# A change to a kernel

A Trainium2 kernel in raw Bass. Each change is traced through the code before it is run; then its result is given, and at the end why.

## The inputs

From the reference program:

~~~python
D_MODEL = 1024
BATCH = 1
SEQ = 256
DEPTH = 2
GRID_W = 64
D_MIX = D_MODEL
D_ATTN = D_MIX // 2
N_HEADS = 8
HEAD_DIM = D_ATTN // N_HEADS
WIN_ROWS = 8
WIN_COLS = 16
D_POOL = D_MIX - D_ATTN
POOL_WINDOWS = (2, 4, 8, 16)
N_POOL_GROUPS = len(POOL_WINDOWS)
POOL_GROUP_DIM = D_POOL // N_POOL_GROUPS
D_IN_PROJ = 3 * D_ATTN + D_POOL
D_FF = 2816
RMS_EPS = 1e-6
NEG_INF = -1e30
kernel_name = "hybrid_natten_pool_macaron_block"
_drawn_inputs = setup_inputs
def setup_inputs(seed: int = 0) -> dict:
    key = jax.random.key(seed)
    ks = jax.random.split(key, 20)
    f32 = jnp.float32
    def nrm(k, shape, fan_in):
        return jax.random.normal(k, shape, f32) * (fan_in ** -0.5)
    def gain(k, shape):
        return 1.0 + 0.05 * jax.random.normal(k, shape, f32)
    return {
        "x": jax.random.normal(ks[0], (BATCH, SEQ, D_MODEL), f32),
        "ffn1_norm": gain(ks[1], (DEPTH, D_MODEL)),
        "ffn1_w_gate": nrm(ks[2], (DEPTH, D_MODEL, D_FF), D_MODEL),
        "ffn1_w_up": nrm(ks[3], (DEPTH, D_MODEL, D_FF), D_MODEL),
        "ffn1_w_down": nrm(ks[4], (DEPTH, D_FF, D_MODEL), D_FF),
        "mix_norm": gain(ks[5], (DEPTH, D_MODEL)),
        "w_in": nrm(ks[6], (DEPTH, D_MODEL, D_IN_PROJ), D_MODEL),
        "rpb": 0.5 * jax.random.normal(ks[7], (DEPTH, N_HEADS, 2 * WIN_ROWS - 1, 2 * WIN_COLS - 1), f32),
        "w_pool": nrm(ks[8], (DEPTH, N_POOL_GROUPS, POOL_GROUP_DIM, POOL_GROUP_DIM), POOL_GROUP_DIM),
        "pool_scale": gain(ks[9], (DEPTH, D_POOL)),
        "w_out": nrm(ks[10], (DEPTH, D_MIX, D_MODEL), D_MIX),
        "ffn2_norm": gain(ks[11], (DEPTH, D_MODEL)),
        "ffn2_w_gate": nrm(ks[12], (DEPTH, D_MODEL, D_FF), D_MODEL),
        "ffn2_w_up": nrm(ks[13], (DEPTH, D_MODEL, D_FF), D_MODEL),
        "ffn2_w_down": nrm(ks[14], (DEPTH, D_FF, D_MODEL), D_FF),
        "final_norm": gain(ks[15], (D_MODEL,)),
    }
def setup_inputs(seed=0):
    import zlib
    import numpy as np
    out = dict(_drawn_inputs(seed))
    spreads = {}
    factors = {}
    for name, (base, spread) in spreads.items():
        noise = np.random.default_rng([zlib.crc32(name.encode()), seed]).standard_normal(out[name].shape)
        drawn = base * np.exp(spread * noise) if base else spread * noise
        out[name] = __import__('jax').numpy.asarray(drawn.astype(out[name].dtype))
    for name, factor in factors.items():
        out[name] = (out[name] * factor).astype(out[name].dtype)
    return out
~~~

## The kernel

This version passes the check below. Parts that the changes do not touch are left out, as marked.

~~~python
from contextlib import ExitStack
import concourse.bass as bass
from concourse import mybir
D_MODEL = 1024
SEQ = 256
DEPTH = 2
GRID_W = 64
N_HEADS = 8
HEAD_DIM = 64
WIN_ROWS = 8
WIN_COLS = 16
D_ATTN = N_HEADS * HEAD_DIM
POOL_WINDOWS = (2, 4, 8, 16)
N_GROUPS = len(POOL_WINDOWS)
POOL_FROM = 128 - max(POOL_WINDOWS) // 2
D_FF = 2816
RMS_EPS = 1e-6
P = 128
TT = SEQ // P
KT = D_MODEL // P
ROWS = SEQ // GRID_W
FC = 256
N_FF_CHUNKS = D_FF // FC
LAST = N_FF_CHUNKS - 1
UNIT = 2048
HALF = UNIT // 2
BANK = 512
SLOTS = 3
DELTAS = ROWS + 2
STAGES = 3
WARM_UP = 8
GATHER_FROM = 2
PAGE_PAD = 480
FF1 = dict(g=(0, 1), d=2, stage=0)
FF2 = dict(g=(2, 0), d=1, stage=2)
MIX_SLOTS = [1, 2, 0, 2, 0, 1, 2, 0, 1, 2, 0, 1]
MIX_LOADS = [0, 1, 2, 5, 3, 4, 6, 7, 8, 9, 10, 11]
def unit_counts():
    count = [0] * SLOTS
    before = []
    for stage in (FF1, None, FF2):
        before.append(tuple(count))
        if stage is None:
            for s in MIX_SLOTS:
                count[s] += 1
        else:
            count[stage["g"][0]] += N_FF_CHUNKS + 1
            count[stage["g"][1]] += N_FF_CHUNKS
            count[stage["d"]] += N_FF_CHUNKS - 1
    return before, tuple(count)
BEFORE, PER_LAYER = unit_counts()
def mix_before(j):
    before = [b for b in range(j) if MIX_SLOTS[b] == MIX_SLOTS[j]]
    return before[-1] if before else None
def trunk(nc, x, ffn1_norm, ffn1_w_gate, ffn1_w_up, ffn1_w_down, mix_norm, w_in, rpb, w_pool,
          pool_scale, w_out, ffn2_norm, ffn2_w_gate, ffn2_w_up, ffn2_w_down, final_norm,
# ... lines 57 to 59 left out
    ACT = mybir.ActivationFunctionType
    ALU = mybir.AluOpType
    ctx = ExitStack()
    with ctx:
        def sb(name, shape, dt=F32):
            return ctx.enter_context(nc.sbuf_tensor(name, shape, dt))
        def sem(name):
            return ctx.enter_context(nc.semaphore(name))
# ... lines 68 to 71 left out
        xt_hi = sb("xt_hi", [P, TT, KT, P], F32R)
        xt_lo = sb("xt_lo", [P, TT, KT, P], F32R)
# ... lines 74 to 77 left out
        gated = sb("gated", [P, TT, FC])
        resid = sb("resid", [P, TT, D_MODEL])
        normed = sb("normed", [P, TT, D_MODEL])
        z = sb("z", [P, TT, 4, 512])
# ... lines 82 to 87 left out
        w_pool_sb = sb("w_pool_sb", [P, N_GROUPS, P])
        ident = sb("ident", [P, P])
        gain_rows = [sb(f"gain_rows{j}", [DEPTH * KT, P]) for j in range(STAGES)]
        mask = sb("mask", [P, GRID_W])
        gains = sb("gains", [P, STAGES, DEPTH, KT])
        pool_scale_sb = sb("pool_scale_sb", [P, N_GROUPS])
        wait_mark = sb("wait_mark", [P, 1])
# ... lines 95 to 98 left out
        mean_eps = sb("mean_eps", [P, TT])
        eps = sb("eps", [P, 1])
        rstd = sb("rstd", [P, TT, 1])
        rstd_factors = sb("rstd_factors", [P, 2])
        rstd_scaled = sb("rstd_scaled", [P, TT, 2])
        minus_half = sb("minus_half", [P, 1])
        row_max = sb("row_max", [P, N_HEADS, TT])
        neg_max = sb("neg_max", [P, N_HEADS, TT])
        row_sum = sb("row_sum", [P, N_HEADS, TT])
        inv_sum = sb("inv_sum", [P, N_HEADS, TT])
        bias_dram = nc.dram_tensor("bias_scratch", [DEPTH, P, N_HEADS * DELTAS * GRID_W], F32,
                                   kind="Internal").ap()
        ps = ctx.enter_context(nc.psum_tensor("ps", [P, 8, BANK], F32))
        def acc(t, dh):
            return ps[:, 2 + 2 * t + dh, :]
        def diff_t(g):
            return z[:, g // 2, 1, (g % 2) * SEQ:(g % 2 + 1) * SEQ]
        raw_ready = [sem(f"raw_ready{s}") for s in range(SLOTS)]
        hi_ready = [sem(f"hi_ready{s}") for s in range(SLOTS)]
        lo_ready = [sem(f"lo_ready{s}") for s in range(SLOTS)]
        g0_used = sem("g0_used")
        down_used = sem("down_used")
        z_used = sem("z_used")
        w_out_used = sem("w_out_used")
        first_raw = [sem(f"first_raw{q}") for q in range(6)]
        ident_loaded = sem("ident_loaded")
        tables_loaded = sem("tables_loaded")
        x_loaded = [sem(f"x_loaded{t}") for t in range(TT)]
        x_half_loaded = sem("x_half_loaded")
        bias_rows_loaded = sem("bias_rows_loaded")
        gains_loaded = [sem(f"gains_loaded{j}") for j in range(STAGES)]
        gains_t_ready = sem("gains_t_ready")
        gains_stored = sem("gains_stored")
        params_loaded = sem("params_loaded")
        bias_loaded = sem("bias_loaded")
# ... lines 134 to 141 left out
        xt_ready = sem("xt_ready")
        xt_hi_ready = sem("xt_hi_ready")
        xt_lo_ready = sem("xt_lo_ready")
        gu_ready = [sem(f"gu_ready{t}") for t in range(TT)]
# ... lines 146 to 178 left out
        def raw_count(slot, n):
            return 32 * n + 32 if slot == FF1["d"] else 32 * n
        def unit_no(layer, stage, slot, k):
            return layer * PER_LAYER[slot] + (BEFORE[stage][slot] + k)
        def mix_number(layer, j):
            return unit_no(layer, 1, MIX_SLOTS[j], MIX_SLOTS[:j].count(MIX_SLOTS[j]))
        def chunk_no(layer, ff, i):
            return layer * (2 * N_FF_CHUNKS) + ((ff["stage"] // 2) * N_FF_CHUNKS + i)
        def first_unit(layer, ff, a):
            return ff["g"][a], unit_no(layer, ff["stage"], ff["g"][a], 0)
        def gt_no(layer, ff, i):
            return layer * (2 * (N_FF_CHUNKS + 1)) + ((ff["stage"] // 2) * (N_FF_CHUNKS + 1) + i)
        def down_no(layer, ff, i):
            return layer * (2 * LAST) + ((ff["stage"] // 2) * LAST + i)
        block = ctx.enter_context(nc.Block())
        @block.sync
        def _(sp):
            def wait_raw_free(slot, n):
                sp.wait_ge(lo_ready[slot], 4 * n + 1)
            def load_gate_up(layer, ff, weights, i, a):
                slot = ff["g"][a]
                wait_raw_free(slot, unit_no(layer, ff["stage"], slot, i))
                dst = w_raw[slot][:, :].rearrange("p (k m c) -> p k m c", k=4, m=2)
                for m, w in enumerate(weights[:2]):
                    src = w[bass.ds(layer, 1), a * 512:(a + 1) * 512, bass.ds(i * FC, FC)]
                    sp.dma_start(dst[:, :, m, :], src.rearrange("o (k p) c -> p (o k) c", p=P)
                                 ).then_inc(raw_ready[slot], 16)
            def load_down(layer, ff, weights, i, slot, k):
                wait_raw_free(slot, unit_no(layer, ff["stage"], slot, k))
                dst = w_raw[slot][:, :].rearrange("p (k c) -> p k c", k=2)
                for kt in range(2):
                    src = weights[2][bass.ds(layer, 1), bass.ds(i * FC + kt * P, P), :]
                    sp.dma_start(dst[:, kt, :], src.rearrange("o p c -> p (o c)")
                                 ).then_inc(raw_ready[slot], 16)
            def load_first(layer, ff, weights):
                def quarter(a, k0, k1, q):
                    slot = ff["g"][a]
                    dst = w_raw[slot][:, :].rearrange("p (k m c) -> p k m c", k=4, m=2)
                    for m, w in enumerate(weights[:2]):
                        src = w[layer, a * 512 + k0 * P:a * 512 + k1 * P, 0:FC]
                        sp.dma_start(dst[:, k0:k1, m, :], src.rearrange("(k p) c -> p k c", p=P)
                                     ).then_inc(first_raw[q], 16)
                sp.dma_start(resid[:, 0, 0:512], x[0, 0:P, 0:512]).then_inc(x_half_loaded, 16)
                quarter(0, 0, 1, 0)
                sp.dma_start(resid[:, 0, 512:], x[0, 0:P, 512:]).then_inc(x_loaded[0], 16)
                for k in range(1, 4):
                    quarter(0, k, k + 1, k)
                sp.dma_start(resid[:, 1, :], x[0, P:2 * P, :]).then_inc(x_loaded[1], 16)
                quarter(1, 0, 2, 4)
                quarter(1, 2, 4, 5)
            def load_ff(layer, ff, weights, begun=0):
                for i in range(begun, 2):
                    load_gate_up(layer, ff, weights, i, 0)
                    load_gate_up(layer, ff, weights, i, 1)
                load_down(layer, ff, weights, 0, ff["d"], 0)
                with sp.Fori(2, N_FF_CHUNKS) as i:
                    load_gate_up(layer, ff, weights, i, 0)
                    load_gate_up(layer, ff, weights, i, 1)
                    load_down(layer, ff, weights, i - 1, ff["d"], i - 1)
                load_down(layer, ff, weights, LAST, ff["g"][0], N_FF_CHUNKS)
# ... lines 239 to 304 left out
            def load_bias(layer, after):
                pool.wait_ge(g0_used, chunk_no(layer, FF1, after) + 1)
                pool.wait_ge(bias_rows_loaded, 16 * 2 * N_HEADS * (layer + 1))
                pool.dma_start(bias[:, :, :, :].rearrange("p h d c -> p (h d c)"),
                               bias_dram[layer, :, :]).then_inc(bias_loaded, 16)
# ... lines 310 to 331 left out
        def _(act):
            norm_gains = (ffn1_norm, mix_norm, ffn2_norm)
            def load_gain(j):
                act.dma_start(gain_rows[j][:, :], norm_gains[j].rearrange("l (k p) -> (l k) p", p=P)
                              ).then_inc(gains_loaded[j], 16)
            load_gain(0)
            act.dma_start(ident[:, :], identity).then_inc(ident_loaded, 16)
            for j in (1, 2):
                load_gain(j)
            act.wait_ge(eps_ready, 1)
            nc.scalar.activation(table_seed[:, :], eps[:, :], ACT.Silu)
            def load_params(layer):
                act.dma_start(w_pool_sb[:, :, :], w_pool[layer, :, :, :].rearrange("g c d -> c g d")
                              ).then_inc(params_loaded, 16)
                with nc.allow_non_contiguous_dma(reason="512 words, once for each layer"):
                    act.dma_start(pool_scale_sb[:, :],
                                  pool_scale[layer, :].rearrange("(g c) -> c g", c=P)
                                  ).then_inc(params_loaded, 16)
            def load_tables():
                act.dma_start(mask[:, :], col_mask).then_inc(tables_loaded, 16)
                act.dma_start(pool_m[:, :, :, :], pool_matrix.rearrange("(k p) g q -> p k g q", p=P)
                              ).then_inc(tables_loaded, 16)
                act.dma_start(final_gain[:, :],
                              final_norm.rearrange("(o n) -> o n", o=1).to_broadcast([P, D_MODEL])
                              ).then_inc(tables_loaded, 16)
            def split_hi(slot, n, used=None, gains_of=None, halves=(0, 1)):
# ... lines 358 to 361 left out
                for h in halves:
                    if gains_of is None:
                        part = slice(h * HALF, (h + 1) * HALF)
                        nc.scalar.activation(w_hi[slot][:, part], w_raw[slot][:, part], ACT.Copy
                                             ).then_inc(hi_ready[slot], 2)
                        continue
                    for k in range(2 * h, 2 * h + 2):
                        part = slice(k * BANK, (k + 1) * BANK)
                        stage, layer, first = gains_of
                        g = gains[:, stage, layer, first + k:first + k + 1]
                        nc.scalar.activation(w_hi[slot][:, part], w_raw[slot][:, part], ACT.Copy,
                                             scale=g).then_inc(hi_ready[slot], 1)
            def squares(number, t):
                if number == 0:
                    act.wait_ge(x_loaded[t], 16)
                    if t == 0:
                        act.wait_ge(x_half_loaded, 16)
                else:
                    act.wait_ge(resid_ready[t], 2 * number)
                nc.scalar.activation(normed[:, t, :], resid[:, t, :], ACT.Square,
                                     scale=D_MODEL ** -0.5, accum_out=mean_sq[:, t:t + 1]).then_inc(sq_ready[t], 1)
            def store_xt_hi(number, t, h):
                act.wait_ge(xt_ready, number * 4 + (2 * t + h + 1))
                nc.scalar.activation(xt_hi[:, t, 4 * h:4 * h + 4, :], ps[:, 6 + h, :],
                                     ACT.Copy).then_inc(xt_hi_ready, 1)
            def norm(layer, stage, late, late_used):
                number = layer * STAGES + stage
                for h in range(2):
                    store_xt_hi(number, 0, h)
                split_hi(*late, used=late_used, gains_of=(stage, layer, 4))
                squares(number, 0)
                for h in range(2):
                    store_xt_hi(number, 1, h)
                squares(number, 1)
            def first_hi(q, a, k):
                slot = FF1["g"][a]
                part = slice(k * BANK, (k + 1) * BANK)
                act.wait_ge(first_raw[q], 32)
                nc.scalar.activation(w_hi[slot][:, part], w_raw[slot][:, part], ACT.Copy,
                                     scale=gains[:, 0, 0, 4 * a + k:4 * a + k + 1]
                                     ).then_inc(hi_ready[slot], 1)
            def first_norm():
                store_xt_hi(0, 0, 0)
                act.wait_ge(gains_stored, 1)
                for k in range(2):
                    first_hi(k, 0, k)
                store_xt_hi(0, 0, 1)
                for k in range(2, 4):
                    first_hi(k, 0, k)
                for h in range(2):
                    store_xt_hi(0, 1, h)
                squares(0, 0)
                for k in range(4):
                    first_hi(4 + k // 2, 1, k)
                squares(0, 1)
                act.wait_ge(gains_stored, 2)
            def store_gt_hi(layer, ff, i):
                act.wait_ge(gt_ready, gt_no(layer, ff, i) + 1)
                nc.scalar.activation(gt_hi[:, 0, :, :, :], ps[:, 6, :], ACT.Copy
                                     ).then_inc(gt_hi_ready, 1)
            def store_last_gt_hi(layer, ff, t):
                act.wait_ge(gt_ready, gt_no(layer, ff, LAST + t) + 1)
                nc.scalar.activation(gt_hi[:, 1, :, t, :],
                                     ps[:, t, 0:FC].rearrange("p (k q) -> p k q", k=2),
                                     ACT.Copy).then_inc(gt_hi_ready, 1)
            def silu_of(layer, ff, i, t):
                act.wait_ge(gu_ready[t], chunk_no(layer, ff, i) + 1)
                nc.scalar.activation(silu[:, t, :], ps[:, t, 0:FC], ACT.Silu, scale=rstd[:, t, :]
                                     ).then_inc(silu_ready[t], 1)
            def unit_g0(layer, ff, i, gained=True):
                split_hi(ff["g"][0], unit_no(layer, ff["stage"], ff["g"][0], i),
                         used=(g0_used, chunk_no(layer, ff, i)),
                         gains_of=(ff["stage"], layer, 0) if gained else None)
            def unit_g1(layer, ff, i):
                split_hi(ff["g"][1], unit_no(layer, ff["stage"], ff["g"][1], i),
                         gains_of=(ff["stage"], layer, 4))
            def unit_down(layer, ff, i):
                split_hi(ff["d"], unit_no(layer, ff["stage"], ff["d"], i),
                         used=(down_used, down_no(layer, ff, i + 1)))
            def ff_stage(layer, ff, following=None):
                for t in range(TT):
                    act.wait_ge(scaled_ready[t], layer * STAGES + (ff["stage"] + 1))
                silu_of(layer, ff, 0, 0)
                unit_g0(layer, ff, 1)
# ... lines 446 to 467 left out
            def mix_unit(layer, j):
                b = mix_before(j)
                if b is None:
                    used = None
                elif b >= 8:
                    used = (w_out_used, layer * 3 + (b - 7))
                elif b % 2 == 0:
                    used = (z_used, layer * 4 + (b // 2 + 1))
                else:
                    used = (z_ready, layer * 8 + (b + 1))
                split_hi(MIX_SLOTS[j], mix_number(layer, j), used,
                         gains_of=(1, layer, 4 * (j % 2)) if j < 8 else None)
            def store_qp(layer, c, t):
                act.wait_ge(z_ready, layer * 8 + (2 * c + t + 1))
                nc.scalar.activation(z[:, t, c, :], ps[:, t, :], ACT.Copy,
                                     scale=rstd_scaled[:, t, 1:2] if c == 0 else rstd[:, t, :]
                                     ).then_inc(z_qp_stored, 1)
            def exps(layer, h):
                act.wait_ge(max_ready, layer * N_HEADS + (h + 1))
                for t in range(TT):
                    done = nc.scalar.activation(
                        scores[:, h, t, :], scores[:, h, t, :], ACT.Exp,
                        bias=neg_max[:, h, t:t + 1], accum_out=row_sum[:, h, t:t + 1])
                done.then_inc(probs_ready, 1)
            def store_probs_t(layer, h):
                act.wait_ge(probs_t_ready, layer * N_HEADS + (h + 1))
                nc.scalar.activation(scores[:, h, :, :].rearrange("p t c -> p (t c)"),
                                     ps[:, 6 + h % 2, :], ACT.Copy).then_inc(probs_t_stored, 1)
            def mix_stage(layer):
                mix_unit(layer, 2)
                for t in range(TT):
                    act.wait_ge(scaled_ready[t], layer * STAGES + 2)
                store_qp(layer, 0, 0)
                store_qp(layer, 0, 1)
# ... lines 502 to 530 left out
                for g in range(N_GROUPS):
                    act.wait_ge(pooled_ready, layer * 2 + (g // 2 + 1))
                    nc.scalar.activation(
                        xt_hi[:, :, 4 + g, :],
                        ps[:, 4 + g // 2, (g % 2) * SEQ:(g % 2 + 1) * SEQ]
                        .rearrange("p (t q) -> p t q", t=TT),
                        ACT.Copy, scale=pool_scale_sb[:, g:g + 1]).then_inc(pooled_hi_ready, 1)
                mix_unit(layer, 10)
                for b in range(2):
# ... lines 540 to 560 left out
            for h in range(2):
                part = slice(h * BANK, (h + 1) * BANK)
                act.wait_ge(resid_ready[1], 2 * (STAGES * DEPTH - 1) + h + 1)
                nc.scalar.activation(z[:, 1, h, :], resid[:, 1, part], ACT.Square,
                                     scale=D_MODEL ** -0.5, accum_out=half_sq[:, h:h + 1]
                                     ).then_inc(half_sq_ready[h], 1)
            act.wait_ge(rstd_ready[1], STAGES * DEPTH + 1)
            act.wait_ge(gained_ready, 1)
            nc.scalar.activation(normed[:, 1, 0:BANK], z[:, 1, 2, :], ACT.Copy, scale=rstd[:, 1, :]
                                 ).then_inc(out_ready[1][0], 1)
        @block.vector
        def _(dve):
            nc.vector.memset(zeros[:, :].bitcast(F32), 0.0).then_inc(zeros_ready, 1)
            for slot in range(SLOTS):
                nc.vector.memset(seeds[:, slot:slot + 1], 0.0).then_inc(lo_ready[slot], 1)
            def split_lo(slot, n, gains_of=None, halves=(0, 1)):
                for h in halves:
                    if gains_of is None:
                        part = slice(h * HALF, (h + 1) * HALF)
                        dve.wait_ge(hi_ready[slot], 4 * n + (2 * h + 2))
                        nc.vector.tensor_tensor(w_lo[slot][:, part], w_raw[slot][:, part],
                                                w_hi[slot][:, part].bitcast(F32), ALU.subtract
                                                ).then_inc(lo_ready[slot], 2)
                        continue
                    for k in range(2 * h, 2 * h + 2):
                        part = slice(k * BANK, (k + 1) * BANK)
                        dve.wait_ge(hi_ready[slot], 4 * n + (k + 1))
                        stage, layer, first = gains_of
                        g = gains[:, stage, layer, first + k:first + k + 1]
                        nc.vector.scalar_tensor_tensor(
                            w_lo[slot][:, part], w_raw[slot][:, part], g,
                            w_hi[slot][:, part].bitcast(F32), ALU.mult, ALU.subtract
                        ).then_inc(lo_ready[slot], 1)
            def add_to_residual(number, t, h):
                part = slice(h * BANK, (h + 1) * BANK)
                dve.wait_ge(acc_ready[t], 2 * (number - 1) + h + 1)
                nc.vector.tensor_tensor(resid[:, t, part], acc(t, h), resid[:, t, part],
                                        ALU.add).then_inc(resid_ready[t], 1)
            def store_xt_lo(number, t, h):
                dve.wait_ge(xt_hi_ready, number * 4 + (2 * t + h + 1))
                nc.vector.tensor_tensor(
                    xt_lo[:, t, 4 * h:4 * h + 4, :],
                    ps[:, 6 + h, :].rearrange("p (k q) -> p k q", k=4),
                    xt_hi[:, t, 4 * h:4 * h + 4, :].bitcast(F32), ALU.subtract
                ).then_inc(xt_lo_ready, 1)
            def norm(layer, stage, late, early=None):
                number = layer * STAGES + stage
                for h in range(2):
                    add_to_residual(number, 0, h)
                if early:
                    split_lo(*early, gains_of=(stage, layer, 0))
                for h in range(2):
                    store_xt_lo(number, 0, h)
                for h in range(2):
                    add_to_residual(number, 1, h)
                split_lo(*late, gains_of=(stage, layer, 4))
                for h in range(2):
                    store_xt_lo(number, 1, h)
            def first_norm():
                slots = FF1["g"]
                store_xt_lo(0, 0, 0)
                split_lo(slots[0], 0, gains_of=(0, 0, 0), halves=(0,))
                store_xt_lo(0, 0, 1)
                split_lo(slots[0], 0, gains_of=(0, 0, 0), halves=(1,))
                for h in range(2):
                    store_xt_lo(0, 1, h)
                split_lo(slots[1], 0, gains_of=(0, 0, 4))
            def gate(layer, ff, i, t):
                dve.wait_ge(silu_ready[t], chunk_no(layer, ff, i) + 1)
                nc.vector.scalar_tensor_tensor(gated[:, t, :], ps[:, t, FC:2 * FC],
                                               rstd_scaled[:, t, 0:1], silu[:, t, :], ALU.mult, ALU.mult
                                               ).then_inc(gated_ready[t], 1)
            def store_gt_lo(layer, ff, i):
                dve.wait_ge(gt_hi_ready, gt_no(layer, ff, i) + 1)
                nc.vector.tensor_tensor(
                    gt_lo[:, 0, :, :, :].rearrange("p k t q -> p (k t q)"), ps[:, 6, :],
                    gt_hi[:, 0, :, :, :].rearrange("p k t q -> p (k t q)").bitcast(F32),
                    ALU.subtract).then_inc(gt_lo_ready, 1)
            def store_last_gt_lo(layer, ff, t):
                dve.wait_ge(gt_hi_ready, gt_no(layer, ff, LAST + t) + 1)
                nc.vector.tensor_tensor(
                    gt_lo[:, 1, :, t, :], ps[:, t, 0:FC].rearrange("p (k q) -> p k q", k=2),
                    gt_hi[:, 1, :, t, :].bitcast(F32), ALU.subtract).then_inc(gt_lo_ready, 1)
            def unit(layer, ff, slot, k, gains_from=None):
                split_lo(slot, unit_no(layer, ff["stage"], slot, k),
                         gains_of=None if gains_from is None else (ff["stage"], layer, gains_from))
            def ff_stage(layer, ff, following=None):
                g0, g1 = ff["g"]
                for t in range(TT):
                    dve.wait_ge(scaled_ready[t], layer * STAGES + (ff["stage"] + 1))
                gate(layer, ff, 0, 0)
                unit(layer, ff, g0, 1, gains_from=0)
# ... lines 653 to 670 left out
            def mix_unit(layer, j, halves=(0, 1)):
                split_lo(MIX_SLOTS[j], mix_number(layer, j),
                         gains_of=(1, layer, 4 * (j % 2)) if j < 8 else None, halves=halves)
            def store_kv(layer, c, t):
                dve.wait_ge(z_ready, layer * 8 + (2 * c + t + 1))
                nc.vector.tensor_scalar(z[:, t, c, :], ps[:, 2 + t, :], rstd[:, t, :], None,
                                        ALU.mult).then_inc(z_kv_stored, 1)
            def add_bias(layer, h):
                dve.wait_ge(scores_ready, layer * N_HEADS + (h + 1))
                nc.vector.memset(wait_mark[:, :], 0.0)
                for t in range(TT):
                    done = nc.vector.tensor_tensor_reduce(
# ... lines 683 to 690 left out
            def normalise(layer, h):
                dve.wait_ge(probs_ready, layer * N_HEADS + (h + 1))
                nc.vector.reciprocal(inv_sum[:, h, :], row_sum[:, h, :]).then_inc(inv_ready, 1)
                dve.wait_ge(inv_ready, layer * N_HEADS + (h + 1))
                for t in range(TT):
                    done = nc.vector.tensor_scalar(scores[:, h, t, :], scores[:, h, t, :],
                                                   inv_sum[:, h, t:t + 1], None, ALU.mult)
                done.then_inc(normalised_ready, 1)
            def store_diffs(layer, j):
                dve.wait_ge(diff_ready, layer * 2 + (j + 1))
                nc.vector.tensor_copy(z[:, j, 1, :], ps[:, 4 + j, :]).then_inc(diff_stored, 1)
            def mix_stage(layer):
                mix_unit(layer, 2)
# ... lines 704 to 711 left out
                for t in range(TT):
                    dve.wait_ge(scaled_ready[t], layer * STAGES + 2)
                mix_unit(layer, 5)
                store_kv(layer, 1, 0)
# ... lines 716 to 748 left out
                for g in range(N_GROUPS):
                    if g % 2 == 0:
                        dve.wait_ge(pooled_hi_ready, layer * N_GROUPS + (g + 2))
                    nc.vector.scalar_tensor_tensor(
                        xt_lo[:, :, 4 + g, :],
                        ps[:, 4 + g // 2, (g % 2) * SEQ:(g % 2 + 1) * SEQ]
                        .rearrange("p (t q) -> p t q", t=TT),
                        pool_scale_sb[:, g:g + 1], xt_hi[:, :, 4 + g, :].bitcast(F32),
                        ALU.mult, ALU.subtract).then_inc(pooled_lo_ready, 1)
                mix_unit(layer, 10)
                for b in range(2):
                    dve.wait_ge(heads_t_hi_ready, layer * 2 + (b + 1))
                    nc.vector.tensor_tensor(
                        xt_lo[:, :, 2 * b:2 * b + 2, :],
                        ps[:, b, :].rearrange("p (g t q) -> p t g q", g=2, t=TT),
                        xt_hi[:, :, 2 * b:2 * b + 2, :].bitcast(F32), ALU.subtract
                    ).then_inc(heads_t_lo_ready, 1)
                mix_unit(layer, 11)
                unit(layer, FF2, FF2["g"][0], 0, gains_from=0)
            def store_gains(n, first, last):
                dve.wait_ge(gains_t_ready, n)
                nc.vector.tensor_copy(
                    gains[:, first:last, :, :].rearrange("p j l k -> p (j l k)"),
                    ps[:, 4 - n, first * DEPTH * KT:last * DEPTH * KT]).then_inc(gains_stored, 1)
            store_gains(1, 0, 1)
            dve.wait_ge(gains_stored, 1)
            for layer in range(DEPTH):
                if layer == 0:
                    first_norm()
                    store_gains(2, 1, STAGES)
                    dve.wait_ge(gains_stored, 2)
                else:
                    norm(layer, 0, first_unit(layer, FF1, 1), early=first_unit(layer, FF1, 0))
                ff_stage(layer, FF1, following=lambda: mix_unit(layer, 0))
                dve.wait_ge(params_loaded, layer * 32 + 32)
                norm(layer, 1, (MIX_SLOTS[1], mix_number(layer, 1)))
                dve.wait_ge(tables_loaded, 48)
                mix_stage(layer)
                norm(layer, 2, first_unit(layer, FF2, 1))
                ff_stage(layer, FF2)
            last = STAGES * DEPTH
            for h in range(2):
                add_to_residual(last, 0, h)
            dve.wait_ge(rstd_ready[0], last + 1)
            for h in range(2):
                part = slice(h * BANK, (h + 1) * BANK)
                nc.vector.scalar_tensor_tensor(
                    normed[:, 0, part], resid[:, 0, part], rstd[:, 0, :],
                    final_gain[:, part], ALU.mult, ALU.mult).then_inc(out_ready[0][h], 1)
            for h in range(2):
                part = slice(h * BANK, (h + 1) * BANK)
                add_to_residual(last, 1, h)
                dve.wait_ge(resid_ready[1], 2 * (last - 1) + h + 1)
                nc.vector.tensor_tensor(z[:, 1, 2 + h, :], resid[:, 1, part], final_gain[:, part],
                                        ALU.mult).then_inc(gained_ready, 1)
            for h in range(2):
                dve.wait_ge(half_sq_ready[h], 1)
            nc.vector.scalar_tensor_tensor(mean_eps[:, 1:2], half_sq[:, 0:1], eps[:, :],
                                           half_sq[:, 1:2], ALU.add, ALU.add
                                           ).then_inc(tail_mean_ready, 1)
            dve.wait_ge(gained_ready, 2)
            dve.wait_ge(rstd_ready[1], last + 1)
            nc.vector.tensor_scalar(normed[:, 1, BANK:], z[:, 1, 3, :], rstd[:, 1, :], None,
                                    ALU.mult).then_inc(out_ready[1][1], 1)
        @block.tensor
        def _(pe):
            def split_products(outs, hi, lo, w_his, w_los, start, stop):
                for o, wh, wl in zip(outs, w_his, w_los):
                    nc.tensor.matmul(o, hi, wh, start=start, stop=False)
                    nc.tensor.matmul(o, hi, wl, start=False, stop=False)
                for o, wh in zip(outs, w_his):
                    last = nc.tensor.matmul(o, lo, wh, start=False, stop=bool(stop))
                    if stop not in (True, False):
                        last.then_inc(stop, 1)
                return last
            def hi_products(out, hi, w_hi_part, w_lo_part, start):
                nc.tensor.matmul(out, hi, w_hi_part, start=start, stop=False)
                nc.tensor.matmul(out, hi, w_lo_part, start=False, stop=False)
            def wait_split(slot, n, quarters):
                pe.wait_ge(lo_ready[slot], 4 * n + (quarters + 1))
            def project_in(bank, t, slots, numbers, used, before={}, after={}):
                for kt in range(KT):
# ... lines 831 to 842 left out
                    if kt in after:
                        after[kt]()
                return last
            def project_first(bank, slots, numbers, number):
                for a in range(2):
                    slot = slots[a]
                    pe.wait_ge(xt_hi_ready, number * 4 + (a + 1))
                    for k in range(4):
                        wait_split(slot, numbers[a], k + 1)
                        cols = slice(k * BANK, (k + 1) * BANK)
                        hi_products(ps[:, bank, :], xt_hi[:, 0, 4 * a + k, :],
                                    w_hi[slot][:, cols], w_lo[slot][:, cols], a + k == 0)
                    pe.wait_ge(xt_lo_ready, number * 4 + (a + 1))
                    for k in range(4):
                        if (a, k) == (1, 0):
                            transpose_resid(number, 1)
                        last = nc.tensor.matmul(ps[:, bank, :], xt_lo[:, 0, 4 * a + k, :],
                                                w_hi[slot][:, k * BANK:(k + 1) * BANK],
                                                start=False, stop=(a, k) == (1, 3))
                return last
            def into_acc(t, slot, number, kt, hi, lo, wait, start=False, stop=False, parts=(0, 1)):
                if wait:
                    wait_split(slot, number, 2 * kt + 2)
                cols = [slice(kt * HALF + dh * BANK, kt * HALF + (dh + 1) * BANK) for dh in parts]
                return split_products([acc(t, dh) for dh in parts], hi, lo,
                                      [w_hi[slot][:, c] for c in cols],
                                      [w_lo[slot][:, c] for c in cols], start, stop)
            def transpose_resid(number, t):
                for h in range(2):
                    if number == 0:
                        pe.wait_ge(*((x_half_loaded, 16) if (t, h) == (0, 0) else (x_loaded[t], 16)))
                    else:
                        pe.wait_ge(resid_ready[t], number * 2 + (h - 1))
                    if t == 1:
                        pe.wait_ge(xt_lo_ready, number * 4 + (h + 1))
                    for k in range(4):
                        c = (4 * h + k) * P
                        last = nc.tensor.transpose(ps[:, 6 + h, k * P:(k + 1) * P],
                                                   resid[:, t, c:c + P], ident[:, :])
                    last.then_inc(xt_ready, 1)
            def gate_up(layer, ff, i, t, before={}):
                numbers = [unit_no(layer, ff["stage"], s, i) for s in ff["g"]]
                return project_in(t, t, ff["g"], numbers, g0_used, before)
            def transpose_gated(layer, ff, i):
                for t in range(TT):
                    pe.wait_ge(gated_ready[t], chunk_no(layer, ff, i) + 1)
                    for k in range(2):
                        last = nc.tensor.transpose(ps[:, 6, (k * TT + t) * P:(k * TT + t + 1) * P],
                                                   gated[:, t, k * P:(k + 1) * P], ident[:, :])
                last.then_inc(gt_ready, 1)
            def transpose_last_gated(layer, ff, t):
                pe.wait_ge(gated_ready[t], chunk_no(layer, ff, LAST) + 1)
                for k in range(2):
                    last = nc.tensor.transpose(ps[:, t, k * P:(k + 1) * P],
                                               gated[:, t, k * P:(k + 1) * P], ident[:, :])
                last.then_inc(gt_ready, 1)
            def down(layer, ff, i, t, k, slot, number, wait, start=False, stop=False, parts=(0, 1)):
                buf = 1 if isinstance(i, int) and i >= LAST else 0
                if wait:
                    pe.wait_ge(gt_lo_ready, gt_no(layer, ff, i) + 1)
                return into_acc(t, slot, number, k, gt_hi[:, buf, k, t, :], gt_lo[:, buf, k, t, :],
                                wait, start, stop, parts)
            def first_gate_up():
                for a in range(2):
                    slot = FF1["g"][a]
                    for t in range(TT):
                        if a == 0 and t == 1:
                            transpose_resid(0, 1)
                        for k in range(4):
                            wait_split(slot, 0, k + 1)
                            if k == 0:
                                pe.wait_ge(xt_lo_ready, 2 * t + a + 1)
                            cols = slice(k * BANK, (k + 1) * BANK)
                            last = split_products(
                                [ps[:, t, :]], xt_hi[:, t, 4 * a + k, :], xt_lo[:, t, 4 * a + k, :],
                                [w_hi[slot][:, cols]], [w_lo[slot][:, cols]],
                                (a, k) == (0, 0), (a, k) == (1, 3))
                        if (a, t) == (0, 1):
                            last.then_inc(g0_used, 1)
                        if a == 1:
                            last.then_inc(gu_ready[t], 1)
            def chunk(layer, ff, i, first):
                d = ff["d"]
                for t in range(TT):
                    pe.wait_ge(gated_ready[t], chunk_no(layer, ff, i))
                    gate_up(layer, ff, i, t).then_inc(gu_ready[t], 1)
                    if t == 0:
                        transpose_gated(layer, ff, i - 1)
                n = unit_no(layer, ff["stage"], d, i - 1)
                for t in range(TT):
                    for k in range(2):
                        last = down(layer, ff, i - 1, t, k, d, n, t == 0, start=first and k == 0)
                last.then_inc(down_used, 1)
            def ff_stage(layer, ff, final=False):
                d = ff["d"]
                number = layer * STAGES + ff["stage"]
                if number == 0:
                    first_gate_up()
                    pe.wait_ge(gains_stored, 2)
                else:
                    project_first(0, ff["g"], [first_unit(layer, ff, a)[1] for a in range(2)], number
                                  ).then_inc(gu_ready[0], 1)
                    gate_up(layer, ff, 0, 1,
                            {0: lambda: pe.wait_ge(xt_lo_ready, number * 4 + 3),
                             4: lambda: pe.wait_ge(xt_lo_ready, number * 4 + 4)}
                            ).then_inc(gu_ready[1], 1)
                chunk(layer, ff, 1, True)
                with pe.Fori(2, LAST) as i:
                    chunk(layer, ff, i, False)
                for t in range(TT):
                    pe.wait_ge(gated_ready[t], chunk_no(layer, ff, LAST))
                    gate_up(layer, ff, LAST, t).then_inc(gu_ready[t], 1)
                    if t == 0:
                        transpose_gated(layer, ff, LAST - 1)
                n = unit_no(layer, ff["stage"], d, LAST - 1)
                m = unit_no(layer, ff["stage"], ff["g"][0], N_FF_CHUNKS)
                for t in range(TT):
                    transpose_last_gated(layer, ff, t)
                    for parts in (((0,), (1,)) if final and t == 1 else ((0, 1),)):
                        for k in range(2):
                            last = down(layer, ff, LAST - 1, t, k, d, n, t == 0, parts=parts)
# ... lines 964 to 967 left out
                        for k in range(2):
                            down(layer, ff, LAST + t, t, k, ff["g"][0], m, k == 0 or t == 0,
                                 stop=acc_ready[t] if k == 1 else False, parts=parts)
            def project_z(layer, c, t, before={}, after={}):
                slots = MIX_SLOTS[2 * c:2 * c + 2]
                numbers = [mix_number(layer, 2 * c + a) for a in range(2)]
                project_in(t + 2 * (c % 2), t, slots, numbers, z_used, before, after
                           ).then_inc(z_ready, 1)
            def transpose_heads(layer, c, h):
                for g in range(2):
                    for t in range(TT):
                        col = (2 * h + g) * P
                        last = nc.tensor.transpose(
                            ps[:, 6 + h, (g * TT + t) * P:(g * TT + t + 1) * P],
                            z[:, t, c, col:col + P], ident[:, :])
                last.then_inc(qk_t_ready, 1)
# ... lines 984 to 994 left out
            def wait_probs_t_stored(layer, h):
                pe.wait_ge(probs_t_stored, layer * N_HEADS + (h + 1))
            def transpose_probs(layer, h):
                pe.wait_ge(normalised_ready, layer * N_HEADS + (h + 1))
                if h >= 2:
                    wait_probs_t_stored(layer, h - 2)
                for k in range(TT):
                    for t in range(TT):
                        last = nc.tensor.transpose(
                            ps[:, 6 + h % 2, (k * TT + t) * P:(k * TT + t + 1) * P],
                            scores[:, h, t, k * P:(k + 1) * P], ident[:, :])
                last.then_inc(probs_t_ready, 1)
# ... lines 1007 to 1030 left out
            def pool_linear(layer, j):
                pe.wait_ge(diff_stored, layer * 2 + (j + 1))
                for g in (2 * j, 2 * j + 1):
                    last = nc.tensor.matmul(
                        ps[:, 4 + j, (g % 2) * SEQ:(g % 2 + 1) * SEQ],
                        w_pool_sb[:, g, :], diff_t(g), start=True, stop=True)
                last.then_inc(pooled_ready, 1)
            def out_tile(layer, t, j, k, wait, start=False, stop=False):
                kt = (4, 6, 0, 2)[j - 8] + k
                return into_acc(t, MIX_SLOTS[j], mix_number(layer, j), k, xt_hi[:, t, kt, :],
                                xt_lo[:, t, kt, :], wait, start, stop)
            def mix_stage(layer):
                number = layer * STAGES + 1
# ... lines 1044 to 1052 left out
                def heads_k(h):
                    if h == 0:
                        pe.wait_ge(z_kv_stored, layer * 4 + 2)
                    pe.wait_ge(q_t_stored, layer * 2 + (h + 1))
                    transpose_heads(layer, 1, h)
                def s(pair):
                    if pair == 0:
                        pe.wait_ge(k_t_stored, layer * 2 + 2)
                    pair_scores(layer, pair)
                def t(h):
                    transpose_probs(layer, h)
# ... lines 1064 to 1086 left out
                    if t == 1:
                        last.then_inc(w_out_used, 1)
                for t in range(TT):
                    for j in (10, 11):
                        if t == 0:
                            pe.wait_ge(heads_t_lo_ready, layer * 2 + (j - 9))
                        for k in range(2):
                            last = out_tile(layer, t, j, k, t == 0,
                                            stop=acc_ready[t] if (j, k) == (11, 1) else False)
                        if j == 10 and t == 1:
                            last.then_inc(w_out_used, 1)
                            transpose_resid(number + 1, 0)
            def transpose_gains(j):
                pe.wait_ge(gains_loaded[j], 16)
                rows = DEPTH * KT
                return nc.tensor.transpose(ps[:, 3 if j == 0 else 2, j * rows:(j + 1) * rows], gain_rows[j][:, :],
                                           ident[0:rows, 0:rows])
            pe.wait_ge(zeros_ready, 1)
            for n in range(WARM_UP):
                last = nc.tensor.matmul(ps[:, n % 2, :], zeros[:, 0:P], zeros[:, :],
                                        start=True, stop=True)
            last.then_inc(down_used, 1)
            pe.wait_ge(ident_loaded, 16)
            transpose_gains(0).then_inc(gains_t_ready, 1)
            transpose_resid(0, 0)
            transpose_gains(1)
            transpose_gains(2).then_inc(gains_t_ready, 1)
            for layer in range(DEPTH):
                ff_stage(layer, FF1)
                mix_stage(layer)
                ff_stage(layer, FF2, final=layer == DEPTH - 1)
_INS = ["x", "ffn1_norm", "ffn1_w_gate", "ffn1_w_up", "ffn1_w_down", "mix_norm", "w_in", "rpb",
        "w_pool", "pool_scale", "w_out", "ffn2_norm", "ffn2_w_gate", "ffn2_w_up", "ffn2_w_down",
        "final_norm"]
def _constants():
    import numpy as np
    identity = np.eye(P, dtype=np.float32)
    cols = np.arange(GRID_W)
    start = np.clip(cols - WIN_COLS // 2, 0, GRID_W - WIN_COLS)
    inside = (cols[None, :] >= start[:, None]) & (cols[None, :] < start[:, None] + WIN_COLS)
    col_mask = np.where(inside, np.float32(3.4e38), np.float32(-1e30)).astype(np.float32)
    col_mask = np.tile(col_mask, (P // GRID_W, 1))
    t = np.arange(SEQ)
    pool_matrix = np.zeros((SEQ, N_GROUPS, SEQ), np.float64)
    for g, w in enumerate(POOL_WINDOWS):
        lo, hi = np.clip(t - w // 2, 0, SEQ), np.clip(t - w // 2 + w, 0, SEQ)
        window = (t[:, None] >= lo[None, :]) & (t[:, None] < hi[None, :])
        pool_matrix[:, g, :] = window / (hi - lo)[None, :] - np.eye(SEQ)
    return {"identity": identity, "col_mask": col_mask, "pool_matrix": pool_matrix.astype(np.float32)}
def kernel(**inputs):
    import numpy as _np
# ... lines 1138 to 1143 left out
    for name, a in named.items():
        arrays[f"in_{name}_dram"] = a
        args.append(nc.dram_tensor(f"in_{name}_dram", a.shape, mybir.dt.from_np(a.dtype),
                                   kind="ExternalInput").ap())
    args.append(nc.dram_tensor("out_0_dram", (1, SEQ, D_MODEL), mybir.dt.float32,
# ... lines 1149 to 1153 left out
~~~

## The check

Each version is built for the chip and then run in the instruction-level simulator with its race detector on. The run must end, and the outputs must be finite and agree with the reference within bounds. A version can fail by a data race, a semaphore race, a deadlock, NaN or inf, wrong values, a read of memory that it has not written, or a refusal by the build. The simulator fills memory that was never written with NaN and refuses most reads of bytes that still belong to an earlier tile.

## Change 1, to the kernel above

~~~diff
--- before.py
+++ after.py
@@ -24,6 +24,7 @@
 LAST = N_FF_CHUNKS - 1
 UNIT = 2048
 HALF = UNIT // 2
+HALF_TILE = 64
 BANK = 512
 SLOTS = 3
 DELTAS = ROWS + 2
@@ -111,6 +112,8 @@
         ps = ctx.enter_context(nc.psum_tensor("ps", [P, 8, BANK], F32))
         def acc(t, dh):
             return ps[:, 2 + 2 * t + dh, :]
+        def halves_of(cols):
+            return ps[:, 6:8, cols].rearrange("p b (k c) -> p k b c", c=HALF_TILE)
         def diff_t(g):
             return z[:, g // 2, 1, (g % 2) * SEQ:(g % 2 + 1) * SEQ]
         raw_ready = [sem(f"raw_ready{s}") for s in range(SLOTS)]
@@ -382,8 +385,9 @@
                                      scale=D_MODEL ** -0.5, accum_out=mean_sq[:, t:t + 1]).then_inc(sq_ready[t], 1)
             def store_xt_hi(number, t, h):
                 act.wait_ge(xt_ready, number * 4 + (2 * t + h + 1))
-                nc.scalar.activation(xt_hi[:, t, 4 * h:4 * h + 4, :], ps[:, 6 + h, :],
-                                     ACT.Copy).then_inc(xt_hi_ready, 1)
+                nc.scalar.activation(
+                    xt_hi[:, t, 4 * h:4 * h + 4, :].rearrange("p k (b c) -> p k b c", b=2),
+                    halves_of(slice(h * 256, (h + 1) * 256)), ACT.Copy).then_inc(xt_hi_ready, 1)
             def norm(layer, stage, late, late_used):
                 number = layer * STAGES + stage
                 for h in range(2):
@@ -599,9 +603,10 @@
             def store_xt_lo(number, t, h):
                 dve.wait_ge(xt_hi_ready, number * 4 + (2 * t + h + 1))
                 nc.vector.tensor_tensor(
-                    xt_lo[:, t, 4 * h:4 * h + 4, :],
-                    ps[:, 6 + h, :].rearrange("p (k q) -> p k q", k=4),
-                    xt_hi[:, t, 4 * h:4 * h + 4, :].bitcast(F32), ALU.subtract
+                    xt_lo[:, t, 4 * h:4 * h + 4, :].rearrange("p k (b c) -> p k b c", b=2),
+                    halves_of(slice(h * 256, (h + 1) * 256)),
+                    xt_hi[:, t, 4 * h:4 * h + 4, :].bitcast(F32)
+                    .rearrange("p k (b c) -> p k b c", b=2), ALU.subtract
                 ).then_inc(xt_lo_ready, 1)
             def norm(layer, stage, late, early=None):
                 number = layer * STAGES + stage
@@ -877,8 +882,11 @@
                         pe.wait_ge(xt_lo_ready, number * 4 + (h + 1))
                     for k in range(4):
                         c = (4 * h + k) * P
-                        last = nc.tensor.transpose(ps[:, 6 + h, k * P:(k + 1) * P],
-                                                   resid[:, t, c:c + P], ident[:, :])
+                        for b in range(2):
+                            rows = slice(b * HALF_TILE, (b + 1) * HALF_TILE)
+                            to = (4 * h + k) * HALF_TILE
+                            last = nc.tensor.transpose(ps[:, 6 + b, to:to + HALF_TILE],
+                                                       resid[rows, t, c:c + P], ident[rows, rows])
                     last.then_inc(xt_ready, 1)
             def gate_up(layer, ff, i, t, before={}):
                 numbers = [unit_no(layer, ff["stage"], s, i) for s in ff["g"]]
~~~

### Trace

1. The hunks in order.
 - Hunk 1: a constant `HALF_TILE = 64`.
 - Hunk 2: a helper `halves_of(cols)`, a view of PSUM banks 6 and 7 as p, k, b, c with c = 64.
 - Hunk 3 (`store_xt_hi`, ACT): reads `halves_of(slice(h * 256, (h + 1) * 256))` instead of `ps[:, 6 + h, :]`, and writes `xt_hi` through a (b c) split. `xt_ready` and `xt_hi_ready` are unchanged.
 - Hunk 4 (`store_xt_lo`, DVE): the same source view, with `xt_hi` and `xt_lo` split likewise. Its wait and increment are unchanged.
 - Hunk 5 (`transpose_resid`, PE): eight transposes per h instead of four, each over 64 token rows of `resid`, into `ps[:, 6 + b, to:to + HALF_TILE]`. Its waits and its `xt_ready` increment are unchanged.

2. Shapes and values. For h=0, k=0, b=0 the input is `resid[0:64, t, 0:128]`, the identity is `ident[0:64, 0:64]`, and the output is bank 6, columns 0:64, shape [128, 64]. For h=0, k=3, b=1 the input is rows 64:128, columns 384:512, and the output is bank 7, columns 192:256. For h=1, k=3, b=1, `to` is 7*64 = 448, so the output is bank 7, columns 448:512. `ident[rows, rows]` at 64:128 is a diagonal block, hence a 64 by 64 identity. Input and identity start on the same partition, 0 or 64. Each output is 256 bytes in one bank. In out = in.T @ identity, column c of bank 6+b is token b*64+c. Values and operands are right.

3. The view. `ps[:, 6:8, 0:256]` is [128, 2, 256]. Rearranged it is [128, 4, 2, 64] with steps 64, 512 and 1 words. The destination `xt_hi[:, t, 4 * h:4 * h + 4, :]` splits to [128, 4, 2, 64], with b=1 giving tokens 64 to 127. The shapes agree, and the order k, b, c matches step 2. The source has three free dimensions, the same rank as the printed `heads_t` view `"p (g t q) -> p t g q"`. The Trainium skill says that one instruction may read several PSUM banks on trn2. DVE takes one PSUM input here, the other being `xt_hi` in SBUF. All start at partition 0. This is legal.

4. Do the two row tiles collide on PE? b=0 uses array rows 0 to 63, b=1 rows 64 to 127, and the Trainium skill warns that different row tiles must not write one bank together. b=0 writes only bank 6 and b=1 only bank 7, so this choice of bank closes that question among these transposes.

5. What did that choice do to h? Formerly h=0 was bank 6 and h=1 bank 7. Now each h touches both banks, columns 0:256 for h=0 and 256:512 for h=1. The bytes stay disjoint between the halves. The PSUM page of the Trainium skill says that a different address in the same bank and quadrant still collides, and that two engines must be kept apart by bank and quadrant, with a read against a read included. All outputs and reads cover all 128 partitions, so all four quadrants are shared.

6. Does anything hold PE's h=1 until ACT has read h=0? Take number=0, t=0. PE waits `x_half_loaded` 16, makes eight transposes and raises `xt_ready` to 1. For h=1 it runs `pe.wait_ge(*((x_half_loaded, 16) if (t, h) == (0, 0) else (x_loaded[t], 16)))`, which is a wait on a DMA only. `if t == 1` is false, so there is no wait on `xt_hi_ready` or `xt_lo_ready`. PE then writes banks 6 and 7, columns 256:512. ACT meanwhile runs `act.wait_ge(xt_ready, number * 4 + (2 * t + h + 1))`, satisfied at 1, and reads banks 6 and 7, columns 0:256. No semaphore path runs from that read to the h=1 transposes. The access pair is unordered.

7. A middle trip, number=1, t=0. For h=0 PE waits `resid_ready[0]` at 2*1-1 = 1, and for h=1 at 2. DVE issues both `add_to_residual` instructions consecutively and neither waits on ACT's xt read. PE may therefore write banks 6 and 7 for h=1 as soon as the second add ends, while ACT, released by `xt_ready` = 5, reads the same banks for h=0. Again nothing separates them. The last use, number=5, has the same lines with `resid_ready[0]` at 9 and 10.

8. Does t=1 fare better? For number=0, t=1, h=0 PE waits `xt_lo_ready` 1, meaning DVE has finished (t=0, h=0). The reads of (t=0, h=1) by ACT and DVE, columns 256:512 of both banks, are completed only at `xt_lo_ready` 2, which PE awaits only for h=1. The h=0 write may overlap them. After it, `xt_ready` = 3 starts ACT on (1, 0), while PE's (1, 1) writes wait only for `x_loaded[1]` and `xt_lo_ready` 2. For later numbers the call sits in `project_first` after `pe.wait_ge(xt_lo_ready, number * 4 + (a + 1))` with a=1, so the t=0 reads are closed there. The h=1 writes against ACT's read of (1, 0) stay open.

9. ACT against DVE. In the later `norm`, ACT issues `store_xt_hi(number, 0, 0)` then `store_xt_hi(number, 0, 1)`, the latter waiting only on `xt_ready`. DVE's `store_xt_lo(number, 0, 0)` starts at `xt_hi_ready` number*4+1. ACT's second read and DVE's first now both cover banks 6 and 7, with no wait between them, so this is a read-read collision. Formerly they were in banks 7 and 6. The pooling lines show the contrary care: DVE waits `pooled_hi_ready` at g+2 for g = 0 and 2, so both ACT reads of a bank are done before DVE begins on it.

10. Semaphore counts. `last.then_inc(xt_ready, 1)` sits after the k loop, so there is still one increment per h, on the final b=1 transpose. PE matmuls complete in program order per the Trainium skill, so all eight outputs are done by then. Counts per number stay at 4, and no deadlock or semaphore change appears. Every column read has been written first, so no unwritten read arises either.

11. Weighing. Values, shapes, counts and row tiles hold. The bank layout does not: PE's h=1 transposes and ACT's h=0 read share banks 6 and 7 with no ordering from the first call onward, and the ACT–DVE read pair and the t=1 trips repeat it. The columns differ, so a failure by values is not predicted ahead of it. The forecast is a PSUM bank conflict reported as a data race.

Verdict before the run: it fails with a data race (chance of passing: 4 in 100).

### Result

The version failed with a data race.

~~~text
PsumBankConflict: PSUM bank conflict (core 0): Activation READ(ps) and the earlier PE WRITE(ps) both use PSUM bank 6, partitions 0-31, and nothing orders them: the earlier instruction is PE instruction #24 and engine Activation is only synchronized with PE instructions through #17.
Prior Instruction I-2334 :  PE Matmult out=[dt.float32@ps_set+3520:[[4096, 128], [1, 64]]] in=[dt.float32@ident_set:[[128, 64], [1, 64]], dt.float32@resid_set+896:[[2048, 64], [1, 128]]] start_tensor_calc=True stop_tensor_calc=True is_transpose=True tile_size=(64, 128) tile_position=(0, 0) 
Current Instruction I-576 : ACT Activation wait:S[xt_ready]>=1 out=[dt.float32r@xt_hi_set:[[2048, 128], [1, 512]]] in=[dt.float32@ps_set+3072:[[4096, 128], [64, 4], [512, 2], [1, 64]], 0, 1, 0] func=ActivationFunctionType.Copy  update:S[xt_hi_ready]++1
~~~

## Trying a fix

Step 6 found it: PE #24 is the h=1, k=3, b=0 transpose (`ps_set+3520`), I-576 the h=0 read released at `xt_ready` 1, synchronized only through #17. Steps 8 and 9 show the siblings. Each half must wait until `store_xt_lo` has finished the preceding half.

~~~diff
--- before.py
+++ after.py
@@ -879,6 +879,6 @@
                     else:
                         pe.wait_ge(resid_ready[t], number * 2 + (h - 1))
-                    if t == 1:
-                        pe.wait_ge(xt_lo_ready, number * 4 + (h + 1))
+                    if (t, h) != (0, 0):
+                        pe.wait_ge(xt_lo_ready, number * 4 + (2 * t + h))
                     for k in range(4):
                         c = (4 * h + k) * P
~~~

Waits of 1, 2 and 3 above `number * 4` put each half's PE writes after the preceding ACT and DVE reads; `xt_ready` then orders ACT's next read behind DVE too. The row tiles keep separate banks. The new risk is a cycle, but the printed engine orders reach each awaited store without a later PE result. Left-out callers and the earlier use of bank 7 at h=0 leave some doubt. Chance of passing: 88 in 100.

The patched version passed the check.

The run bears out the cause: with the new waits the program passes (the patched version was not run on a chip). The patch cures the fault. It gives up the overlap of one half's transposes with the readers of the half before, and of ACT's next read with DVE's; the 64-row tiles and their bank pairs stay. "Each half must wait" is too strong: `(t, h) == (0, 0)` gets no such wait, and banks of their own would separate the halves as well.

## Why change 1 failed

The deciding rule is on the PSUM page of the Trainium skill: engines are kept apart by bank and quadrant, so disjoint columns do not help. Before the change, `ps[:, 6 + h, ...]` kept consecutive halves in different banks, and the wait under `if t == 1` covered the reuse of each bank by the t=1 halves. The page says an actual overlap raises `PSUM_COLLISION` and corrupts reads, so a chip is exposed too.

The trace in hindsight. The forecast was right, by the real cause; step 6 decided it and names the reported pair.

Step 8 is false where it says of the (0, 1) reads that "The h=0 write may overlap them". Before `transpose_resid(0, 1)`, PE has passed `wait_split(slot, 0, k + 1)` at k=3, so `lo_ready[0]` is 5. DVE's second-half split raises it from 3 to 5, after `store_xt_lo(0, 0, 1)` in its FIFO, which itself waits for ACT's read.

The failing run settles step 6. The pairs of steps 7 and 9, and step 8's h=1 writes against the (1, 0) read, were not reported by it. The patched version orders them all: PE waits for DVE's preceding store, and ACT's next read waits for PE. Step 7's number=1 call site is not printed, nor are the t=1 calls for numbers 1 and 4, which step 8 places in `project_first`.

To carry over. When a change re-maps transposes or other PSUM outputs across banks, recheck every pair of accesses by different engines that now share a bank and quadrant, reads against reads included; disjoint columns do not replace the separation that different banks gave.
